# A change to a kernel

A Trainium2 kernel in raw Bass. Each change is traced through the code before it is run; then its result is given, and at the end why.

## The inputs

From the reference program:

~~~python
D_MODEL = 1024
BATCH = 1
SEQ = 1024
DEPTH = 1
DEC_BATCH = 1
DEC_SEQ = 64
PAST_LEN = 2048
CHUNK = 64
Q_BLOCK = 128
A_HEADS = 8
NOPE_DIM = 64
ROPE_DIM = 32
V_DIM = 64
Q_LORA = 384
KV_LORA = 256
ROPE_THETA = 10000.0
SM_SCALE = (NOPE_DIM + ROPE_DIM) ** -0.5
R_HEADS = 8
R_HEAD_DIM = 64
R_WIDTH = R_HEADS * R_HEAD_DIM
DECAY_LORA = 64
AAA_LORA = 64
GATE_LORA = 128
RW_COLS = 3 * R_WIDTH + DECAY_LORA + AAA_LORA + GATE_LORA
MLA_COLS = Q_LORA + KV_LORA + ROPE_DIM
IN_COLS = MLA_COLS + RW_COLS
D_MIX = A_HEADS * V_DIM + R_WIDTH
D_FF = -(-8 * D_MODEL // (3 * 256)) * 256
RMS_EPS = 1e-6
LNX_EPS = 64e-5
kernel_name = 'hybrid_mla_rwkv7_stream_step'
~~~

The reference program's inputs, by name, type and shape:

~~~text
x_prompt: float32 [1, 1024, 1024]
x_sample: float32 [1, 64, 1024]
c_prompt: float32 [1, 1024]
c_sample: float32 [1, 1024]
cache_ckv: float32 [1, 1, 2048, 256]
cache_krope: float32 [1, 1, 2048, 32]
state_wkv: float32 [1, 1, 8, 64, 64]
state_shift: float32 [1, 1, 1792]
ada_w: float32 [1, 1024, 6144]
ada_b: float32 [1, 6144]
norm_g: float32 [1, 4, 1024]
w_in: float32 [1, 1024, 2464]
q_norm_g: float32 [1, 384]
kv_norm_g: float32 [1, 256]
w_uq: float32 [1, 384, 768]
w_uk: float32 [1, 256, 8, 64]
w_uv: float32 [1, 256, 8, 64]
rw_mu: float32 [1, 1792]
rw_w0: float32 [1, 512]
rw_w2: float32 [1, 64, 512]
rw_a0: float32 [1, 512]
rw_a2: float32 [1, 64, 512]
rw_g2: float32 [1, 128, 512]
rw_kk: float32 [1, 512]
rw_ka: float32 [1, 512]
rw_rk: float32 [1, 8, 64]
lnx_g: float32 [1, 512]
lnx_b: float32 [1, 512]
w_out: float32 [1, 1024, 1024]
w_gate: float32 [1, 1024, 2816]
w_up: float32 [1, 1024, 2816]
w_down: float32 [1, 2816, 1024]
~~~

## The kernel

This version passes the check below. Parts that the changes do not touch are left out, as marked.

~~~python
from contextlib import ExitStack, contextmanager
import numpy as np
import concourse.bass as bass
from concourse import mybir
F32 = mybir.dt.float32
F32R = mybir.dt.float32r
ALU = mybir.AluOpType
ACT = mybir.ActivationFunctionType
AX_X = mybir.AxisListType.X
P = 128
D = 1024
KD = D // P
TP = 1024
TS = 64
T = TP + TS
PAST = 2048
C = 64
HEADS = 8
PAIRS = HEADS // 2
DH = 64
ROPE = 32
QL, KVL = 384, 256
KQ, KKV = QL // P, KVL // P
RW = 512
KR = RW // P
RW_TILES = 14
MLA_TILES = 6
DFF = 2816
GROUPS = DFF // (2 * P)
TM = T + 1
# ... lines 31 to 35 left out
CH = [(0, 364), (364, 364), (728, 360)]
CM = 363
LEVELS = 6
# ... lines 39 to 78 left out
class Steps:
    def __init__(self, eng, sem):
        self.eng, self.sem, self.base, self.n = eng, sem, 0, 0
    def mark(self, ins):
        ins.then_inc(self.sem, 1)
        self.n += 1
    def wait(self):
        self.eng.wait_ge(self.sem, self.base + self.n)
    def done(self, ins):
        self.mark(ins)
        self.wait()
# ... lines 90 to 98 left out
def build(nc, d):
    with ExitStack() as ctx:
        def sem(name):
            return ctx.enter_context(nc.semaphore(name))
        def place(start, *tensors):
            out = []
            for name, shape, *dt in tensors:
                out.append(nc.alloc_sbuf_tensor_at(name, shape, dt[0] if dt else F32, offset=start))
                start += -(-int(np.prod(shape[1:])) * 4 // 32) * 32
            return *out, start
        (con, vec, mod, gains, cs_c, omm, oma, sh_out, sm, krope, rstd, WA) = place(
# ... lines 110 to 114 left out
            ("krope", [P, T]), ("rstd", [P, T]))
        tile = [P, KD, P]
        wraw0, wraw1, whi0, whi1, wlo0, wlo1, R1 = place(
            WA, ("wraw0", tile), ("wraw1", tile), ("whi0", tile, F32R), ("whi1", tile, F32R), ("wlo0", tile, F32R), ("wlo1", tile, F32R))
        wraw, whi, wlo = [wraw0, wraw1], [whi0, whi1], [wlo0, wlo1]
        hhi, hlo, R2 = place(R1, ("hhi", [P, KD, T], F32R), ("hlo", [P, KD, T], F32R))
        END = nc.sbuf_usable_end
        sq = [P, 4, 364]
        x1, s0, s1, r0, r1, end = place(R2, ("x1", [P, KD, T]), ("sq1_0", sq), ("sq1_1", sq), ("mrow0", [P, P]), ("mrow1", [P, P]))
        sq1, mrow = [s0, s1], [r0, r1]
        assert end <= END
        *slab, end = place(R1, *((f"slab{u}", [P, KD, 512]) for u in range(EARLY)))
        assert end <= R2
        cq, ckv, raw0, raw1, mix, end = place(R2, ("cq", [P, KQ, T]), ("ckv", [P, KKV, T]), ("raw0", [P, TM + 1]), ("raw1", [P, TM + 1]),
                                              ("mix", [P, RW_TILES, TM]))
        raw = [raw0, raw1]
        assert end <= END
        RAW_AT = R2 + (KQ + KKV) * T * 4
        MIX_AT = RAW_AT + 2 * (-(-(TM + 1) * 4 // 32) * 32)
        lw, kk, bb, sqr, rn, w2a2, g2, end = place(R1, ("lw", [P, KR, TM]), ("kk", [P, KR, TM]), ("bb", [P, KR, TM]), ("sqr", [P, TM]),
                                                   ("rn", [P, TM]), ("w2a2", [P, RW]), ("g2", [P, RW]))
        assert end <= R2
        sl0, sl1, end = place(WA, ("sq_lat0", sq), ("sq_lat1", sq))
        sq_lat = [sl0, sl1]
        bn0, bn1, go0, go1, tmp, end = place(WA, ("bn0", [P, TM]), ("bn1", [P, TM]), ("go0", [P, TM]), ("go1", [P, TM]), ("tmp", [P, TM]))
        bonus, gout = [bn0, bn1], [go0, go1]
        assert end <= R1
        cum, pinc0, pneg, bk, ar0, vv, gm0, tt0, xt, bktm0, uv, st0, st1, rhs, end = place(
# ... lines 143 to 148 left out
        assert end <= R1
        gm1, end = place(WA - T * 4, ("gm1", [P, 2, PAIRS, 2 * C]))
        assert end <= WA
        nlev, tt1, end = place(RAW_AT, ("nlev", [P, LEVELS, PAIRS, C]), ("tt1", [P, 2, PAIRS, C]))
        assert end <= MIX_AT
        past, kt0, kt1, qt0, qt1, vt, aw, pinc1, end = place(
            R1, ("past", [P, KKV, PAST]), ("kt0", [P, KEYS]), ("kt1", [P, KEYS]), ("qt0", [P, T]), ("qt1", [P, T]), ("vt", [P, 25, P]), ("aw", [P, 1280]),
            ("pinc1", [P, PAIRS, C + 1]))
        kt, qt = [kt0, kt1], [qt0, qt1]
        assert end <= R2
        ci0, ci1, yb0, yb1, vz0, vz1, ar1, bktm1, pr0, pr1, pt0, pt1, rt0, rt1, end = place(
# ... lines 160 to 164 left out
        OATT_AT = (END - PAIRS * T * 4) // 32 * 32
        assert end <= OATT_AT
        oatt, _ = place(OATT_AT, ("oatt", [P, PAIRS, T]))
        yt, _ = place(R2, ("yt", [P, KR, T]))
        bon, gat, end = place(MIX_AT, ("bon", [P, KR, T]), ("gat", [P, KR, T]))
        assert end <= OATT_AT
        yn, ysq0, ysq1, LATE_AT = place(R1, ("yn", [P, KR, T]), ("ysq0", [P, T]), ("ysq1", [P, T]))
        ysq = [ysq0, ysq1]
        l0, l1, r0, r1, end = place(LATE_AT, ("late0", [P, KD, 512]), ("late1", [P, KD, 512]), ("mrow2", [P, P]), ("mrow3", [P, P]))
        late, late_row = [l0, l1], [r0, r1]
        assert end <= R2
        m1, x2, s0, s1, end = place(R2, ("m1", [P, KD, T]), ("x2", [P, KD, T]), ("sq2_0", sq), ("sq2_1", sq))
        sq2 = [s0, s1]
        assert end <= END
        acc, ahi, alo, draw, dhi0, dhi1, dlo0, dlo1, sil0, sil1, sil2, end = place(
            R2, ("acc", [P, KD, T]), ("ahi", [P, 4, T], F32R), ("alo", [P, 4, T], F32R), ("draw", [P, D]),
            ("dhi0", [P, D], F32R), ("dhi1", [P, D], F32R), ("dlo0", [P, D], F32R), ("dlo1", [P, D], F32R),
            ("sil0", [P, 364]), ("sil1", [P, 364]), ("sil2", [P, 364]))
# ... lines 183 to 189 stand in the diff
        ones = con[:, K_ONES:K_ONES + P]
        block64 = con[:, K_BLOCK:K_BLOCK + P]
        gmask = con[:, K_GMASK:K_GMASK + P]
        eye2 = con[:, K_EYE2:K_EYE2 + C]
        eps_rms = con[:, K_EPS:K_EPS + 1]
        eps_ln = con[:, K_EPS + 1:K_EPS + 2]
        zero = con[:, K_EPS + 2:K_EPS + 3]
        cs = con[:, K_CS:K_CS + T]
# ... lines 198 to 205 left out
        w_in_sem = [sem(f"w_loaded{u}") for u in range(2)]
        w_hi, w_lo = sem("w_hi"), sem("w_lo")
        out_ready = [sem(f"out_ready{u}") for u in range(2)]
        bank_free = [sem(f"bank_free{u}") for u in range(2)]
        sq_ready, sq_used = sem("sq_ready"), sem("sq_used")
# ... lines 211 to 239 left out
        qp_mm, qa_ev, qd_ev = sem("q_mm"), sem("q_nope_evicted"), sem("q_rope_evicted")
        vp_mm, v_ev = sem("v_mm"), sem("v_evicted")
        s_mm, nmax, p_exp, p_norm = sem("scores_ready"), sem("negmax_ready"), sem("exp_ready"), sem("probs_ready")
        t_mm, t_ev, o_mm, o_ev = sem("probs_t_ready"), sem("probs_t_evicted"), sem("out_heads_ready"), sem("out_evicted")
        osplit_hi, osplit_lo = sem("osplit_hi"), sem("osplit_lo")
        x2_in, x2_done, x2_out = sem("x2_in"), sem("x2_done"), sem("x2_out")
        acc_zero = sem("acc_zero")
        d_in, d_hi, d_lo, down_ready = sem("d_loaded"), sem("d_hi"), sem("d_lo"), sem("down_ready")
# ... lines 248 to 260 stand in the diff
            return [(a, n, 0)] if b <= TP else [(a, TP - a, 0), (TP, b - TP, 1)]
        def o_parts(h):
            return [(h[:, 0:KR, :], oatt[:, :, :]), (h[:, KR:KD, :], yt[:, :, :])]
        def load_weight(eng, m, u, first=False):
            if not first:
                eng.wait_ge(w_lo, 2 * m + u - 1)
            eng.dma_start(wraw[u][:, :, :].rearrange("p a b -> p (a b)"), d["w_tiles"][2 * m + u, :, :]).then_inc(w_in_sem[u], 16)
        def split_hi(act, m, u, first=False):
            act.wait_ge(w_in_sem[u], 16 * (m + 1))
            if not first:
                act.wait_ge(out_ready[u], 3 * m)
            nc.scalar.copy(whi[u][:, :, :], wraw[u][:, :, :]).then_inc(w_hi, 1)
        def split_lo(dve, m, u):
            dve.wait_ge(w_hi, 2 * m + u + 1)
            nc.vector.tensor_tensor(wlo[u][:, :, :], wraw[u][:, :, :], whi[u][:, :, :].bitcast(F32), ALU.subtract).then_inc(w_lo, 1)
        def project(pe, m, u, first=False, tokens=None):
            pe.wait_ge(w_lo, 2 * m + u + 1)
            for c, (a, n) in enumerate(CH):
                if tokens is not None:
# ... lines 280 to 283 left out
                for k in range(KD):
                    for w, x in ((whi, hhi), (whi, hlo), (wlo, hhi)):
                        mm = nc.tensor.matmul(out, w[u][:, k, :], x[:, k, a:a + n],
                                              start=(k == 0 and w is whi and x is hhi), stop=(k == KD - 1 and w is wlo))
                mm.then_inc(out_ready[u], 1)
        NORMS = {"n1": (KD, D), "q": (KQ, QL), "kv": (KKV, KVL), "m": (KD, D), "n2": (KD, D), "f": (KD, D)}
        pieces, first_piece, chunk_no = 0, {}, {}
        for r, (name, (k, _)) in enumerate(NORMS.items()):
            chunk_no[name] = 3 * r
            first_piece[name] = pieces
            pieces += 3 * (-(-k // 4))
        def norm_squares(act, name, src, sqbuf, c):
            k = NORMS[name][0]
            per = -(-k // 4)
            a, n = CH[c]
            for j in range(per):
                piece = first_piece[name] + c * per + j
                k0, k1 = 4 * j, min(4 * j + 4, k)
                if piece >= 2:
                    act.wait_ge(sq_used, piece - 1)
                nc.scalar.activation(sqbuf[piece % 2][:, 0:k1 - k0, 0:n], src[:, k0:k1, a:a + n], ACT.Square).then_inc(sq_ready, 1)
        def norm_sum(pe, name, sqbuf, c):
            k = NORMS[name][0]
            per = -(-k // 4)
            a, n = CH[c]
            q = chunk_no[name] + c
            if q >= 2:
                pe.wait_ge(root_ready, q - 1)
            for j in range(per):
                piece = first_piece[name] + c * per + j
                pe.wait_ge(sq_ready, piece + 1)
                for i in range(4 * j, min(4 * j + 4, k)):
                    mm = nc.tensor.matmul(ps[:, 6 + q % 2, 0:n], ones, sqbuf[piece % 2][:, i - 4 * j, 0:n], start=(i == 0), stop=(i == k - 1))
                mm.then_inc(sq_used, 1)
        def norm_root(act, name, c):
            k, width = NORMS[name]
            per = -(-k // 4)
            a, n = CH[c]
            q = chunk_no[name] + c
            act.wait_ge(sq_used, first_piece[name] + (c + 1) * per)
# ... lines 324 to 326 left out
            nc.scalar.activation(rstd[:, a:a + n], ps[:, 6 + q % 2, 0:n], ACT.Sqrt, bias=eps_rms, scale=1.0 / width).then_inc(root_ready, 1)
        def norm_recip(dve, name, c):
            a, n = CH[c]
            q = chunk_no[name] + c
            dve.wait_ge(root_ready, q + 1)
            nc.vector.reciprocal(rstd[:, a:a + n], rstd[:, a:a + n]).then_inc(rstd_ready, 1)
            dve.wait_ge(rstd_ready, q + 1)
# ... lines 334 to 340 left out
        def over_tiles(ap2, k):
            return ap2.unsqueeze(1).broadcast_to([P, k, ap2.shape[1]])
        def interleave(one, costs, other, steps_other):
            done, work = 0, 0
# ... lines 345 to 354 left out
        def _(sp):
# ... lines 356 to 371 left out
            sp.dma_start(d["shift"], sh_out[:, :, :].rearrange("p a b -> p (a b)")).then_inc(stored, 16)
            for u in range(2):
                sp.wait_ge(out_ready[u], 3 * OUT_M)
# ... lines 375 to 377 left out
            sp.dma_start(d["ckv_out"].rearrange("(k p) t -> p k t", p=P), ckv[:, :, :]).then_inc(stored, 16)
            sp.dma_start(d["krope_out"], krope[64:96, :]).then_inc(stored, 16)
# ... lines 380 to 383 left out
            def spill_row(name, j, row, signal):
                sp.dma_start(d[name][j, :, 0:TP], row[:, 0:TP]).then_inc(signal, 16)
                sp.dma_start(d[name][j, :, TP:T], row[:, SAMPLE_COL:TM]).then_inc(signal, 16)
# ... lines 387 to 418 left out
            for e in range(2):
                sp.dma_start(kt[e][64:96, T:KEYS], d["krope_t"]).then_inc(past_in, 16)
# ... lines 421 to 435 left out
            with sp.Fori(1, PAIRS - 1) as hp:
# ... lines 437 to 457 left out
            for u in range(2):
                load_weight(sp, OUT_M, u)
# ... lines 460 to 463 left out
            for c, (a, n) in enumerate(CH):
                sp.dma_start(x2[:, :, a:a + n], d["x_t"].rearrange("(k p) t -> p k t", p=P)[:, :, a:a + n]).then_inc(x2_in, 16)
            with sp.Fori(OUT_M + 1, FF_M) as m:
                for u in range(2):
                    load_weight(sp, m, u)
            for u in range(2):
                load_weight(sp, FF_M, u)
            for c, (a, n) in enumerate(CH):
                sp.wait_ge(x2_done, c + 1)
                sp.dma_start(d["x_mid"].rearrange("(k p) t -> p k t", p=P)[:, :, a:a + n], x2[:, :, a:a + n]).then_inc(x2_out, 16)
            sp.wait_ge(sq_used, first_piece["n2"] + 6)
            def load_down(g, u, first=False):
                if not first:
                    sp.wait_ge(d_lo, 2 * g + u)
                sp.dma_start(draw[:, :], d["w_down"][bass.ds((2 * g + u) * P, P), :]).then_inc(d_in, 16)
# ... lines 479 to 499 stand in the diff
            step = Steps(pool, g_step)
            start_at_one(pool, c_k, c_lev)
            for u in range(2):
                nc.gpsimd.memset(mrow[u][:, :], 0.0).then_inc(mrow_zero, 1)
            pool.wait_ge(lo_ready, 3)
            for u in range(2):
                nc.gpsimd.memset(raw[u][:, 0:1], 0.0).then_inc(raw_zero, 1)
            pool.wait_ge(scan_out, 16 * 2 * SF * KR)
# ... lines 508 to 514 left out
            def prepare(f, u):
# ... lines 516 to 518 left out
                for e in range(2):
                    r = slice(64 * e, 64 * e + 64)
                    k_half = bk[r, :, C * (1 - e):C * (1 - e) + C]
                    nc.gpsimd.tensor_tensor(k_half, cin[u][r, 4, :, :], pneg[r, :, :], ALU.mult).then_inc(c_k, 1)
            def slot_pool(s, u):
                if not isinstance(s, int) or s <= CHUNKS:
                    pool.wait_ge(c_gm, 2 * s + 2 + 1)
                    pool.wait_ge(c_xmm, LEVELS * s + 1)
                    for l in range(LEVELS):
                        for e in range(2):
                            r = slice(64 * e, 64 * e + 64)
                            lv = con[r, K_LEVEL + C * l:K_LEVEL + C * l + C].unsqueeze(1).broadcast_to([64, PAIRS, C])
                            nc.gpsimd.tensor_tensor(nlev[r, l, :, :], gm[u][r, e, :, 0:C], lv, ALU.mult).then_inc(c_lev, 1)
# ... lines 532 to 541 left out
            with pool.Fori(0, CHUNKS // 2 - 1) as s2:
# ... lines 543 to 551 left out
            nc.gpsimd.memset(acc[:, :, :], 0.0).then_inc(acc_zero, 1)
        @block.scalar
        def _(act):
# ... lines 555 to 559 left out
            def put_row(n, row, bank):
# ... lines 561 to 564 left out
                for j in range(4):
                    ins = nc.scalar.copy(row[n % 2][32 * j:32 * j + 2, :], ps[32 * j:32 * j + 2, bank + n % 2, 0:P])
                    if j < 3:
                        step.mark(ins)
                    else:
                        ins.then_inc(mrow_ready, 1)
            def modulation(n, bank):
                act.wait_ge(turned, n + 1)
                for j in range(4):
                    ins = nc.scalar.activation(mod[:, 4 * n + j, :], ps[:, bank, 8 * (n % 4) + 2 * j:8 * (n % 4) + 2 * j + 2], ACT.Identity,
# ... lines 575 to 577 left out
                ins.then_inc(mod_done, 1)
# ... lines 579 to 602 left out
            def put_chunks(u, m, place):
                for c in range(3):
                    act.wait_ge(out_ready[u], 3 * m + c + 1)
                    parts = place(c)
                    for j, (dst, a, n) in enumerate(parts):
                        ins = nc.scalar.copy(dst, ps[:, 3 * u + c, a:a + n])
                        if j == len(parts) - 1:
                            ins.then_inc(bank_free[u], 1)
# ... lines 611 to 625 left out
            def raw_place(u):
                def place(c):
                    a, n = CH[c]
                    if c < 2:
                        return [(raw[u][:, 1 + a:1 + a + n], 0, n)]
                    return [(raw[u][:, 1 + a:1 + TP], 0, TP - a), (raw[u][:, TM + 1 - TS:TM + 1], TP - a, TS)]
# ... lines 632 to 653 left out
            for u in range(2):
                act.wait_ge(out_ready[u], 3 * OUT_M)
# ... lines 656 to 674 left out
            for j in range(KR):
# ... lines 676 to 678 left out
                nc.scalar.activation(sqr[:, :], kk[:, j, :], ACT.Square).then_inc(kk_sq, 1)
# ... lines 680 to 685 left out
            for e in range(2):
                nc.scalar.copy(kt[e][64:96, 0:T], krope[64:96, :]).then_inc(krope_copied, 1)
# ... lines 688 to 700 left out
            def right_side(i):
                act.wait_ge(c_rmm, i + 1)
                nc.scalar.mul(rhs[:, :, :].rearrange("p a b -> p (a b)"), ps[:, WB + 1, 0:PAIRS * C], -1.0).then_inc(c_rev, 1)
# ... lines 704 to 755 left out
            def attend_scalar(hp):
# ... lines 757 to 760 left out
                for e in range(2):
                    for c, (a, n) in enumerate(CH):
                        l = 3 * e + c
                        act.wait_ge(qp_mm, 6 * hp + l + 1)
                        nc.scalar.mul(qt[e][0:64, a:a + n], ps[0:64, 4 + l % 2, 0:n], SCALE).then_inc(qa_ev, 1)
# ... lines 766 to 804 left out
            def y_squares(j):
# ... lines 806 to 808 left out
                nc.scalar.activation(ysq[j % 2][:, :], yt[:, j, :], ACT.Square).then_inc(ysq_done, 1)
# ... lines 810 to 815 left out
            for j in range(KR):
                act.wait_ge(var_mm, j + 1)
                for c, (a, n) in enumerate(CH):
                    ins = nc.scalar.activation(yn[:, j, a:a + n], ps[:, 3 + c, 0:n], ACT.Sqrt, bias=eps_ln, scale=1.0 / DH)
                    if c < 2:
                        step.mark(ins)
                ins.then_inc(y_root, 1)
# ... lines 823 to 831 left out
            split_hi(act, OUT_M, 0)
            split_hi(act, OUT_M, 1)
# ... lines 834 to 839 left out
            for n in range(KD):
                m, u = OUT_M + n // 2, n % 2
                put_chunks(u, m, lambda c: [(m1[:, n, CH[c][0]:CH[c][0] + CH[c][1]], 0, CH[c][1])])
                split_hi(act, m + 1, u)
            for u in range(2):
                act.wait_ge(bank_free[u], 3 * FF_M)
            for c in range(3):
                norm_squares(act, "m", m1, sq2, c)
                norm_root(act, "m", c)
            for c in range(3):
                act.wait_ge(x2_done, c + 1)
                norm_squares(act, "n2", x2, sq2, c)
# ... lines 852 to 854 left out
            def down_hi(g, u):
                act.wait_ge(d_in, 16 * (2 * g + u + 1))
                act.wait_ge(down_ready, 24 * g + 1)
                nc.scalar.copy(dhi[u][:, :], draw[:, :]).then_inc(d_hi, 1)
            def gate(g, slot, j, first=False, last=False):
                m = 2 * g + FF_M + j
                q = 6 * g + 3 * j
                for c, (a, n) in enumerate(CH):
                    act.wait_ge(out_ready[0], 3 * m + c + 1)
                    if not (first and j == 0):
                        act.wait_ge(act_lo, q + c - 2)
                    nc.scalar.activation(sil[c][:, 0:n], ps[:, c, 0:n], ACT.Silu).then_inc(sil_ready, 1)
                if not last:
                    split_hi(act, m + 1, 0)
                if not first:
                    act.wait_ge(down_ready, 24 * (g - 1) + 1)
                for c, (a, n) in enumerate(CH):
                    act.wait_ge(prod_ready, q + c + 1)
                    nc.scalar.copy(ahi[:, slot + j, a:a + n], sil[c][:, 0:n]).then_inc(act_hi, 1)
                if not last:
                    split_hi(act, m + 1, 1)
            act.wait_ge(x2_out, 48)
            gate(0, 0, 0, first=True)
            gate(0, 0, 1, first=True)
            def group(g, slot, last=False):
                gate(g, slot, 0)
                down_hi(g - 1, 0)
                down_hi(g - 1, 1)
                gate(g, slot, 1, last=last)
            with act.Fori(0, (GROUPS - 3) // 2) as it:
                group(2 * it + 1, 2)
# ... lines 886 to 896 stand in the diff
            step = Steps(dve, v_step)
            start_at_one(dve, c_gm, c_sev, o_ev, qd_ev, d_added)
            dve.wait_ge(vec_in, 16)
            dve.wait_ge(const_in, 16)
            step.mark(nc.vector.tensor_scalar(omm[:, :], vec[:, V_MU:V_MU + 14], -1.0, 1.0, ALU.mult, ALU.add))
            step.mark(nc.vector.tensor_scalar(oma[:, :], vec[:, V_KA:V_KA + 4], -1.0, 1.0, ALU.mult, ALU.add))
            def times_rstd(dst, src, c):
                a, n = CH[c]
                nc.vector.tensor_tensor(dst[:, :, a:a + n], src[:, :, a:a + n], over_tiles(rstd[:, a:a + n], KD), ALU.mult).then_inc(xn_ready, 1)
            def rest(src, c, count):
                a, n = CH[c]
                dve.wait_ge(hi_ready, count + 1)
                nc.vector.tensor_tensor(hlo[:, :, a:a + n], src[:, :, a:a + n], hhi[:, :, a:a + n].bitcast(F32), ALU.subtract).then_inc(lo_ready, 1)
            for c in range(3):
                norm_recip(dve, "n1", c)
                dve.wait_ge(x_in[c], 16)
                times_rstd(x1, x1, c)
            def gain(which, at0, plus, last=False):
                g = vec[:, V_NORM + 8 * which:V_NORM + 8 * which + 8].unsqueeze(2).broadcast_to([P, 8, 2])
                ins = nc.vector.scalar_tensor_tensor(out=gains[:, which, :, :], in0=mod[:, at0:at0 + 8, :], scalar=plus, in1=g,
                                                     op0=ALU.add, op1=ALU.mult)
                ins.then_inc(gains_done, 1)
            dve.wait_ge(mod_done, EARLY)
            gain(0, 8, 1.0)
            split_lo(dve, 0, 0)
            split_lo(dve, 0, 1)
            for c in range(3):
                rest(x1, c, c)
            for n in range(MLA_TILES):
                m, u = n // 2, n % 2
                split_lo(dve, m + 1, u)
                if n == MLA_TILES - 1:
                    dve.wait_ge(bank_free[u], 3 * m + 3)
                    step.mark(nc.vector.tensor_tensor(krope[64:96, :], mix[64:96, 12, 0:T], cs[64:96, :], ALU.mult))
                    step.done(nc.vector.tensor_tensor(mix[64:96, 13, 0:T], mix[96:128, 12, 0:T], cs[96:128, :], ALU.mult))
                    nc.vector.tensor_tensor(krope[64:96, :], krope[64:96, :], mix[64:96, 13, 0:T], ALU.add).then_inc(krope_put, 1)
                    dve.wait_ge(krope_put, 1)
            def shift_mix(j, u):
                dve.wait_ge(raw_ready, j + 1)
                m2 = mix[:, bass.ds(j, 1), :].rearrange("p a b -> p (a b)")
                nc.vector.scalar_tensor_tensor(out=m2, in0=raw[u][:, 1:TM + 1], scalar=omm[:, bass.ds(j, 1)], in1=m2,
                                               op0=ALU.mult, op1=ALU.add).then_inc(mix_done, 1)
            step.wait()
            for u in range(2):
                split_lo(dve, MLA_TILES // 2 + 1, u)
                shift_mix(u, u)
            with dve.Fori(0, RW_TILES // 2 - 2) as i:
                for u in range(2):
                    split_lo(dve, i + MLA_TILES // 2 + 2, u)
# ... lines 946 to 948 left out
            for name, src, k, v0 in (("q", cq, KQ, V_QG), ("kv", ckv, KKV, V_KVG)):
                for c, (a, n) in enumerate(CH):
                    norm_recip(dve, name, c)
                    dve.wait_ge(sq_used, first_piece[name] + c + 1)
                    for t in range(k):
                        ins = nc.vector.scalar_tensor_tensor(out=src[:, t, a:a + n], in0=src[:, t, a:a + n], scalar=vec[:, v0 + t:v0 + t + 1],
                                                             in1=rstd[:, a:a + n], op0=ALU.mult, op1=ALU.mult)
                        if t < k - 1:
                            step.mark(ins)
                        else:
                            ins.then_inc(qkv_norm, 1)
            thirds = lambda ap: ap.rearrange("p (c n) -> p c n", c=3)
            dve.wait_ge(mix_done, RW_TILES)
            for u in range(2):
                dve.wait_ge(out_ready[u], 3 * OUT_M)
            for j in range(KR):
                nc.vector.tensor_scalar(kk[:, j, :], mix[:, KR + j, :], vec[:, V_KK + j:V_KK + j + 1], None, ALU.mult).then_inc(kk_raw, 1)
# ... lines 966 to 972 left out
                nc.vector.scalar_tensor_tensor(out=bonus[j % 2][:, :], in0=mix[:, j, :], scalar=vec[:, V_RK + j:V_RK + j + 1], in1=mix[:, KR + j, :],
                                               op0=ALU.mult, op1=ALU.mult).then_inc(bonus_raw, 1)
# ... lines 975 to 979 left out
                nc.vector.tensor_tensor(bb[:, j, :], bb[:, j, :], kk[:, j, :], ALU.mult).then_inc(pre_done, 1)
                dve.wait_ge(bonus_mm, j + 1)
                nc.vector.tensor_tensor(thirds(bonus[j % 2][:, :]), ps[:, 3:6, 0:CM], thirds(mix[:, 2 * KR + j, :]), ALU.mult).then_inc(bonus_done, 1)
            def prepare_sums(f, u):
                dve.wait_ge(cin_in[u], 8 * f + 16 - 8 * u)
                dve.wait_ge(c_exp, f + 1)
                for p in range(PAIRS):
                    ins = nc.vector.tensor_tensor_scan(cum[:, p, 1:C + 1], ones[:, 0:C], cin[u][:, 0, p, :], 0.0, ALU.mult, ALU.add)
                    if p < PAIRS - 1:
                        step.mark(ins)
                    else:
                        ins.then_inc(c_cum, 1)
            def prepare_rows(f, u):
# ... lines 993 to 999 left out
                nc.vector.tensor_tensor(bk[64:128, :, C:2 * C], x[64:128, 2, :, :], pneg[64:128, :, :], ALU.mult).then_inc(c_ab, 1)
            def causal(j, u):
                dve.wait_ge(c_lev, 2 * LEVELS * j + 1)
                at_least(dve, c_ymm, j)
                for e in range(2):
                    dve.wait_ge(c_gmm, 2 * j + e + 1)
                    nc.vector.tensor_tensor(gm[u][:, e, :, :], ps[:, WB + e, :].rearrange("p (a b) -> p a b", a=PAIRS),
                                            gmask.unsqueeze(1).broadcast_to([P, PAIRS, P]), ALU.mult).then_inc(c_gm, 1)
            def invert_first(j, u):
# ... lines 1009 to 1013 left out
                nc.vector.tensor_tensor(tt[u][:, 1, :, :], ps[:, WB, 0:PAIRS * C].rearrange("p (a b) -> p a b", a=PAIRS), eye4, ALU.add).then_inc(c_tev, 1)
                step.wait()
            def invert_level(j, u, l):
# ... lines 1017 to 1020 left out
                nc.vector.tensor_tensor(t2, t2, ps[:, WB, 0:n * PAIRS * C], ALU.add).then_inc(c_tev, 1)
            def next_state(i, u, last):
# ... lines 1023 to 1026 left out
                nc.vector.tensor_tensor(st[:, :, :], st[:, :, :], pinc[u][:, :, C:C + 1].broadcast_to([P, PAIRS, DH]), ALU.mult).then_inc(c_sev, 1)
# ... lines 1028 to 1073 left out
            def job_norm(jb, hp):
# ... lines 1075 to 1079 left out
                nc.vector.tensor_scalar(probs[u][r, 0:n], probs[u][r, 0:n], sm[r, 2, u:u + 1], None, ALU.mult).then_inc(p_norm, 1)
# ... lines 1081 to 1084 left out
            def attend_vector(hp):
# ... lines 1086 to 1089 left out
                for e in range(2):
                    for c, (a, n) in enumerate(CH):
# ... lines 1092 to 1098 left out
                        nc.vector.tensor_tensor(qt[e][64:96, a:a + n], rtmp[0][64:96, 0:n], rtmp[1][64:96, 0:n], ALU.add).then_inc(qd_ev, 1)
# ... lines 1100 to 1125 left out
            for j in range(KR):
                for c, (a, n) in enumerate(CH):
                    dve.wait_ge(mean_mm, 3 * j + c + 1)
                    ins = nc.vector.scalar_tensor_tensor(out=yt[:, j, a:a + n], in0=ps[:, c, 0:n], scalar=-1.0 / DH, in1=yt[:, j, a:a + n],
                                                         op0=ALU.mult, op1=ALU.add)
                    if c < 2:
                        step.mark(ins)
                ins.then_inc(yc_done, 1)
            step.wait()
            dve.wait_ge(yc_done, KR)
            for j in range(KR):
                dve.wait_ge(y_root, j + 1)
                step.done(nc.vector.reciprocal(yn[:, j, :], yn[:, j, :]))
                dve.wait_ge(ysq_done, j + 1)
                nc.vector.tensor_tensor(yt[:, j, :], yt[:, j, :], yn[:, j, :], ALU.mult).then_inc(y_norm, 1)
            dve.wait_ge(bg_back, 32)
            for j in range(KR):
                dve.wait_ge(y_affine, j + 1)
                step.done(nc.vector.tensor_tensor(yt[:, j, :], yt[:, j, :], bon[:, j, :], ALU.add))
                nc.vector.tensor_tensor(yt[:, j, :], yt[:, j, :], gat[:, j, :], ALU.mult).then_inc(rw_done, 1)
# ... lines 1146 to 1151 left out
            for i, (dst, src) in enumerate(o_parts(hlo)):
# ... lines 1153 to 1155 left out
            split_lo(dve, OUT_M, 0)
            split_lo(dve, OUT_M, 1)
            for n in range(KD):
                split_lo(dve, OUT_M + 1 + n // 2, n % 2)
            def residual(dst, src, which, c, signal):
                parts = [(k, b, w, s) for k in range(KD) for b, w, s in segments(c)]
                for i, (k, b, w, s) in enumerate(parts):
                    ins = nc.vector.scalar_tensor_tensor(out=dst[:, k, b:b + w], in0=src[:, k, b:b + w], scalar=gains[:, which, k, s:s + 1],
                                                         in1=dst[:, k, b:b + w], op0=ALU.mult, op1=ALU.add)
                    if i < len(parts) - 1:
                        step.mark(ins)
                    else:
                        ins.then_inc(signal, 1)
            dve.wait_ge(x2_in, 48)
            for c, (a, n) in enumerate(CH):
                norm_recip(dve, "m", c)
                step.done(nc.vector.tensor_tensor(m1[:, :, a:a + n], m1[:, :, a:a + n], over_tiles(rstd[:, a:a + n], KD), ALU.mult))
                residual(x2, m1, 1, c, x2_done)
            step.wait()
            dve.wait_ge(x2_done, 3)
            for c in range(3):
                norm_recip(dve, "n2", c)
                times_rstd(m1, x2, c)
            for c in range(3):
                rest(m1, c, 3 + c)
# ... lines 1181 to 1187 stand in the diff
                    split_lo(dve, m + 1, 0)
                for c, (a, n) in enumerate(CH):
# ... lines 1190 to 1213 stand in the diff
            with dve.Fori(0, (GROUPS - 3) // 2) as it:
                group(2 * it + 1, 2)
# ... lines 1216 to 1232 stand in the diff
                pe.sem_inc(waited, 1)
            start_at_one(pe, c_tr, c_xmm, c_ymm, c_smm, c_tmm, c_umm, t_mm, o_mm, down_ready)
            pe.wait_ge(const_in, 16)
            def ada(n, source, filled, bank):
                pe.wait_ge(filled, 16 * ((n - EARLY) // 2 + 1 if n >= EARLY else 1))
                if n % EARLY >= 2:
                    pe.wait_ge(mrow_ready, n - 1)
                for k in range(KD):
                    for j in range(4):
                        mm = nc.tensor.matmul(ps[32 * j:32 * j + 2, bank + n % 2, 0:P], cs_c[:, k, :], source[:, k, P * j:P * j + P],
                                              start=(k == 0), stop=(k == KD - 1))
# ... lines 1244 to 1251 left out
            for n in range(EARLY):
                if n < 3:
                    norm_sum(pe, "n1", sq1, n)
# ... lines 1255 to 1261 left out
            with pe.Fori(1, OUT_M) as m:
# ... lines 1263 to 1266 left out
            for name in ("q", "kv"):
                for c in range(3):
                    norm_sum(pe, name, sq_lat, c)
# ... lines 1270 to 1525 left out
            for j in range(KR):
# ... lines 1527 to 1529 left out
                for c, (a, n) in enumerate(CH):
# ... lines 1531 to 1537 left out
            with pe.Fori(OUT_M, FF_M) as m:
                for u in range(2):
                    project(pe, m, u)
            for name in ("m", "n2"):
                for c in range(3):
                    norm_sum(pe, name, sq2, c)
            def down(g, slot, first=False):
                pe.wait_ge(d_lo, 2 * g + 2)
                pe.wait_ge(act_lo, 6 * g + 6)
                for x in range(24):
                    k, (a, n) = x // 3, CH[x % 3]
                    if not (first and x < 2):
                        pe.wait_ge(d_added, 24 * g + x - 1 + 1)
                    for u in range(2):
                        for w, y in ((dhi, ahi), (dhi, alo), (dlo, ahi)):
                            mm = nc.tensor.matmul(ps[:, 6 + x % 2, 0:n], w[u][:, P * k:P * k + P], y[:, slot + u, a:a + n],
                                                  start=(u == 0 and w is dhi and y is ahi), stop=(u == 1 and w is dlo))
                    mm.then_inc(down_ready, 1)
            pe.wait_ge(lo_ready, 6)
            def group(g, slot):
# ... lines 1558 to 1560 left out
            def ff_project(g, j, u):
                m = 2 * g + FF_M + j
                pe.wait_ge(w_lo, 2 * m + u + 1)
                for c, (a, n) in enumerate(CH):
                    pe.wait_ge((sil_ready, prod_ready)[u], 6 * g + 3 * j + c - 2)
                    products(m, u, c)
            def products(m, u, c):
                a, n = CH[c]
                for k in range(KD):
                    for w, x in ((whi, hhi), (whi, hlo), (wlo, hhi)):
                        mm = nc.tensor.matmul(ps[:, 3 * u + c, 0:n], w[u][:, k, :], x[:, k, a:a + n],
                                              start=(k == 0 and w is whi and x is hhi), stop=(k == KD - 1 and w is wlo))
                mm.then_inc(out_ready[u], 1)
            for u in range(2):
                pe.wait_ge(bank_free[u], 3 * FF_M)
                pe.wait_ge(w_lo, 2 * FF_M + u + 1)
                for c in range(3):
                    products(FF_M, u, c)
            for u in range(2):
                ff_project(0, 1, u)
            group(1, 2)
            down(0, 0, first=True)
            with pe.Fori(0, (GROUPS - 3) // 2) as it:
                group(2 * it + 2, 0)
                down(2 * it + 1, 2)
                group(2 * it + 3, 2)
# ... lines 1587 to 1595 stand in the diff
    t[:, K_ONES:K_ONES + P] = 1.0
    half = np.arange(P) // 64
    t[:, K_BLOCK:K_BLOCK + P] = half[:, None] == half[None, :]
    s, tok = (np.arange(P) % C)[:, None], np.arange(C)[None, :]
    t[:, K_GMASK:K_GMASK + C] = s < tok
    t[:, K_GMASK + C:K_GMASK + 2 * C] = s <= tok
    for l in range(LEVELS):
        m = 2 ** l
        t[:, K_LEVEL + C * l:K_LEVEL + C * l + C] = -1.0 * ((s // (2 * m) == tok // (2 * m)) & (s // m % 2 == 0) & (tok // m % 2 == 1))
# ... lines 1605 to 1614 left out
def kernel(**inputs):
# ... lines 1616 to 1618 left out
    def columns(v):
        return np.reshape(v, (-1, P)).T
    def tiles(w):
        return np.reshape(w, (KD, P, -1, P)).transpose(2, 1, 0, 3).reshape(-1, P, KD * P)
# ... lines 1623 to 1630 left out
    gate_up = np.stack([gate, up], axis=1).reshape(-1, P, KD * P)
# ... lines 1632 to 1636 left out
    c2 = np.stack([x["c_prompt"][0].reshape(KD, P), x["c_sample"][0].reshape(KD, P)]).transpose(2, 1, 0).reshape(P, 2 * KD)
    vectors = np.concatenate([columns(x[n][0]) for n in ("norm_g", "q_norm_g", "kv_norm_g", "rw_mu", "rw_w0", "rw_a0", "rw_kk", "rw_ka",
                                                       "rw_rk", "lnx_g", "lnx_b", "ada_b")] + [c2, columns(x["state_shift"][0, 0])], axis=1)
    arrays = {
        "table": shape_table(),
        "vectors": vectors,
        "x_t": np.concatenate([x["x_prompt"][0], x["x_sample"][0]]).T,
# ... lines 1644 to 1648 left out
        "w_down": x["w_down"][0],
        "ckv_t": x["cache_ckv"][0, 0].T,
        "krope_t": x["cache_krope"][0, 0].T,
        "state0": x["state_wkv"][0, 0].reshape(PAIRS, 2, DH, DH).transpose(1, 3, 0, 2).reshape(P, PAIRS * DH),
    }
    outs = {"y": (D, T), "ckv_out": (KVL, T), "krope_out": (ROPE, T), "wkv": (2, P, PAIRS * DH), "shift": (P, 2 * RW_TILES)}
# ... lines 1655 to 1661 left out
    for name, shape in {"scan": (CHUNKS + 1, P, SF, PAIRS, C), "y_chunks": (CHUNKS + 1, P, PAIRS * C),
                        "bonus_rows": (KR, P, T), "gate_rows": (KR, P, T)}.items():
# ... lines 1664 to 1673 left out
~~~

## The check

Each version is built for the chip and then run in the instruction-level simulator with its race detector on. The run must end, and the outputs must be finite and agree with the reference within bounds. A version can fail by a data race, a semaphore race, a deadlock, NaN or inf, wrong values, a read of memory that it has not written, or a refusal by the build. The simulator fills memory that was never written with NaN and refuses most reads of bytes that still belong to an earlier tile.

## Change 1, to the kernel above

~~~diff
--- before.py
+++ after.py
@@ -183,7 +183,8 @@
         dhi, dlo, sil = [dhi0, dhi1], [dlo0, dlo1], [sil0, sil1, sil2]
         assert end <= END
         x3, _ = place(R1, ("x3", [P, KD, T]))
-        s0, s1, _ = place(R2 + KD * T * 4, ("sq3_0", sq), ("sq3_1", sq))
+        s0, s1, end = place(R1 + KD * T * 4, ("sq3_0", sq), ("sq3_1", sq))
+        assert end <= R2
         sq3 = [s0, s1]
         ps = ctx.enter_context(nc.psum_tensor("ps", [P, 8, 512], F32))
         ident = con[:, K_IDENT:K_IDENT + P]
@@ -248,13 +249,13 @@
         d_added = sem("down_added")
         sil_ready, act_hi, act_lo, prod_ready = sem("silu_ready"), sem("act_hi"), sem("act_lo"), sem("product_ready")
         krope_copied = sem("krope_copied")
-        x3_in, y_done, stored = sem("x3_in"), sem("y_done"), sem("stored")
+        x3_in, scaled, y_done, stored = sem("x3_in"), sem("scaled"), sem("y_done"), sem("stored")
         def start_at_one(eng, *sems):
             for x in sems:
                 eng.sem_inc(x, 1)
         OUT_M = (MLA_TILES + RW_TILES) // 2
         FF_M = OUT_M + KD // 2
-        A_TILES = 2 * FF_M + 4 * GROUPS
+        END_M = FF_M + 2 * GROUPS
         def segments(c):
             a, n = CH[c]
             b = a + n
@@ -479,21 +480,30 @@
             load_weight(sp, FF_M + 1, 0)
             load_weight(sp, FF_M + 1, 1)
             load_down(0, 0, first=True)
-            with sp.Fori(1, GROUPS) as g:
+            with sp.Fori(1, GROUPS - 1) as g:
                 for j in range(2):
                     for u in range(2):
                         load_weight(sp, 2 * g + FF_M + j, u)
                 load_down(g - 1, 1)
                 load_down(g, 0)
-            load_down(GROUPS - 1, 1)
-            for u in range(2):
-                sp.wait_ge(out_ready[u], 3 * (FF_M + 2 * GROUPS))
+            for j in range(2):
+                for u in range(2):
+                    load_weight(sp, END_M - 2 + j, u)
+            load_down(GROUPS - 2, 1)
+            for u in range(2):
+                sp.wait_ge(w_lo, 2 * END_M + u - 1)
+                sp.dma_start(wraw[u][:, :, :].rearrange("p a b -> p (a b)"),
+                             d["w_down"][(2 * GROUPS - 2 + u) * P:(2 * GROUPS - 1 + u) * P, :]).then_inc(w_in_sem[u], 16)
+            for u in range(2):
+                sp.wait_ge(out_ready[u], 3 * END_M)
             sp.wait_ge(x2_out, 48)
             sp.dma_start(x3[:, :, :], d["x_mid"].rearrange("(k p) t -> p k t", p=P)).then_inc(x3_in, 16)
             for c, (a, n) in enumerate(CH):
-                sp.wait_ge(y_done, c + 1)
-                sp.dma_start(d["y"].rearrange("(k p) t -> p k t", p=P)[:, :, a:a + n], x3[:, :, a:a + n]).then_inc(stored, 16)
-            sp.wait_ge(stored, 16 * 6)
+                for j in range(2):
+                    sp.wait_ge(y_done, 2 * c + j + 1)
+                    sp.dma_start(d["y"].rearrange("(k p) t -> p k t", p=P)[:, 4 * j:4 * j + 4, a:a + n],
+                                 x3[:, 4 * j:4 * j + 4, a:a + n]).then_inc(stored, 16)
+            sp.wait_ge(stored, 16 * 9)
             sp.wait_ge(state_out, 32)
         @block.gpsimd
         def _(pool):
@@ -886,11 +896,22 @@
                 group(2 * it + 2, 0)
             group(GROUPS - 2, 2)
             group(GROUPS - 1, 0, last=True)
-            down_hi(GROUPS - 1, 0)
-            down_hi(GROUPS - 1, 1)
-            act.wait_ge(d_added, 24 * GROUPS + 1)
-            for c in range(3):
-                norm_squares(act, "f", acc, sq3, c)
+            for u in range(2):
+                split_hi(act, END_M, u)
+            for c, (a, n) in enumerate(CH):
+                for j in range(2):
+                    piece = first_piece["f"] + 2 * c + j
+                    act.wait_ge(sq_used, piece - 1)
+                    act.wait_ge(d_added, 24 * (GROUPS - 1) + 8 * c + 4 * j + 5)
+                    nc.scalar.activation(sq3[piece % 2][:, 0:4, 0:n], acc[:, 4 * j:4 * j + 4, a:a + n], ACT.Square).then_inc(sq_ready, 1)
+                act.wait_ge(sq_ready, first_piece["f"] + 2 * c + 2)
+                parts = [(k, b, w, s) for k in range(KD) for b, w, s in segments(c)]
+                for i, (k, b, w, s) in enumerate(parts):
+                    ins = nc.scalar.mul(acc[:, k, b:b + w], acc[:, k, b:b + w], gains[:, 3, k, s:s + 1])
+                    if i < len(parts) - 1:
+                        step.mark(ins)
+                    else:
+                        ins.then_inc(scaled, 1)
                 norm_root(act, "f", c)
         @block.vector
         def _(dve):
@@ -1181,7 +1202,7 @@
             def down_lo(g, u):
                 dve.wait_ge(d_hi, 2 * g + u + 1)
                 nc.vector.tensor_tensor(dlo[u][:, :], draw[:, :], dhi[u][:, :].bitcast(F32), ALU.subtract).then_inc(d_lo, 1)
-            def product(g, slot, j, last=False):
+            def product(g, slot, j, last=False, adding=None):
                 m = 2 * g + FF_M + j
                 q = 6 * g + 3 * j
                 if not last:
@@ -1190,24 +1211,30 @@
                     dve.wait_ge(sil_ready, q + c + 1)
                     dve.wait_ge(out_ready[1], 3 * m + c + 1)
                     nc.vector.tensor_tensor(sil[c][:, 0:n], sil[c][:, 0:n], ps[:, 3 + c, 0:n], ALU.mult).then_inc(prod_ready, 1)
-                for c, (a, n) in enumerate(CH):
+                    if c == 2 and adding is not None:
+                        add_down(adding, 0)
                     dve.wait_ge(act_hi, q + c + 1)
                     nc.vector.tensor_tensor(alo[:, slot + j, a:a + n], sil[c][:, 0:n], ahi[:, slot + j, a:a + n].bitcast(F32),
                                             ALU.subtract).then_inc(act_lo, 1)
-                if not last:
+                if adding is None:
                     split_lo(dve, m + 1, 1)
-            def add_down(g):
-                for x in range(24):
-                    k, (a, n) = x // 3, CH[x % 3]
-                    dve.wait_ge(down_ready, 24 * g + x + 1 + 1)
-                    nc.vector.tensor_tensor(acc[:, k, a:a + n], acc[:, k, a:a + n], ps[:, 6 + x % 2, 0:n], ALU.add).then_inc(d_added, 1)
+            def add_down(g, x):
+                k, (a, n) = x // 3, CH[x % 3]
+                dve.wait_ge(down_ready, 24 * g + x + 1 + 1)
+                if x == 0:
+                    dve.wait_ge(d_added, 24 * g + 1)
+                nc.vector.tensor_tensor(acc[:, k, a:a + n], acc[:, k, a:a + n], ps[:, 6 + x % 2, 0:n], ALU.add).then_inc(d_added, 1)
             def group(g, slot, last=False):
                 product(g, slot, 0)
                 down_lo(g - 1, 0)
                 down_lo(g - 1, 1)
-                product(g, slot, 1, last=last)
-                dve.wait_ge(d_added, 24 * (g - 1) + 1)
-                add_down(g - 1)
+                product(g, slot, 1, last=last, adding=g - 1)
+                for x in range(1, 24):
+                    add_down(g - 1, x)
+                    if last and x == 4:
+                        split_lo(dve, END_M, 0)
+                    if x == 8:
+                        split_lo(dve, 2 * g + FF_M + 2, 1)
             dve.wait_ge(acc_zero, 1)
             product(0, 0, 0)
             product(0, 0, 1)
@@ -1216,17 +1243,28 @@
                 group(2 * it + 2, 0)
             group(GROUPS - 2, 2)
             group(GROUPS - 1, 0, last=True)
-            down_lo(GROUPS - 1, 0)
-            down_lo(GROUPS - 1, 1)
+            def add_last(x):
+                c, k = x // 8, x % 8
+                a, n = CH[c]
+                dve.wait_ge(down_ready, 24 * (GROUPS - 1) + x + 1 + 1)
+                nc.vector.tensor_tensor(acc[:, k, a:a + n], acc[:, k, a:a + n], ps[:, x % 6, 0:n], ALU.add).then_inc(d_added, 1)
+            def finish(c):
+                a, n = CH[c]
+                norm_recip(dve, "f", c)
+                dve.wait_ge(scaled, c + 1)
+                for j in range(2):
+                    h = slice(4 * j, 4 * j + 4)
+                    step.done(nc.vector.tensor_tensor(acc[:, h, a:a + n], acc[:, h, a:a + n], over_tiles(rstd[:, a:a + n], 4), ALU.mult))
+                    nc.vector.tensor_tensor(x3[:, h, a:a + n], x3[:, h, a:a + n], acc[:, h, a:a + n], ALU.add).then_inc(y_done, 1)
             dve.wait_ge(d_added, 24 * (GROUPS - 1) + 1)
-            add_down(GROUPS - 1)
-            dve.wait_ge(d_added, 24 * GROUPS + 1)
+            for x in range(16):
+                add_last(x)
             dve.wait_ge(x3_in, 16)
-            for c, (a, n) in enumerate(CH):
-                norm_recip(dve, "f", c)
-                dve.wait_ge(sq_used, first_piece["f"] + 2 * c + 2)
-                step.done(nc.vector.tensor_tensor(acc[:, :, a:a + n], acc[:, :, a:a + n], over_tiles(rstd[:, a:a + n], KD), ALU.mult))
-                residual(x3, acc, 3, c, y_done)
+            finish(0)
+            for x in range(16, 24):
+                add_last(x)
+            finish(1)
+            finish(2)
         @block.tensor
         def _(pe):
             def before_small():
@@ -1587,9 +1625,26 @@
                 down(2 * it + 2, 0)
             group(GROUPS - 1, 0)
             down(GROUPS - 2, 2)
-            down(GROUPS - 1, 0)
-            for c in range(3):
-                norm_sum(pe, "f", sq3, c)
+            pe.wait_ge(w_lo, 2 * END_M + 2)
+            pe.wait_ge(act_lo, 6 * GROUPS)
+            pe.wait_ge(sil_ready, 6 * GROUPS)
+            pe.wait_ge(prod_ready, 6 * GROUPS)
+            for x in range(24):
+                c, k = x // 8, x % 8
+                a, n = CH[c]
+                if x >= 6:
+                    pe.wait_ge(d_added, 24 * (GROUPS - 1) + x - 4)
+                for u in range(2):
+                    for w, y in ((whi, ahi), (whi, alo), (wlo, ahi)):
+                        mm = nc.tensor.matmul(ps[:, x % 6, 0:n], w[u][:, k, :], y[:, u, a:a + n],
+                                              start=(u == 0 and w is whi and y is ahi), stop=(u == 1 and w is wlo))
+                mm.then_inc(down_ready, 1)
+                if x == 11:
+                    pe.wait_ge(d_added, 24 * (GROUPS - 1) + 1)
+                    norm_sum(pe, "f", sq3, 0)
+                if x == 19:
+                    norm_sum(pe, "f", sq3, 1)
+            norm_sum(pe, "f", sq3, 2)
 def shape_table():
     t = np.zeros((P, K_ALL), np.float32)
     t[:, K_IDENT:K_IDENT + P] = np.eye(P)
~~~

### Trace

1. Hunks in order.
- `sq3` moves from `R2 + KD*T*4` to `R1 + KD*T*4`, behind `x3`.
- New semaphore `scaled`; `END_M` replaces `A_TILES`.
- SP: last group peeled; the last two `w_down` row blocks go to `wraw[u]` on `w_in_sem`; six `y` stores; `stored` target 16*9.
- ACT: `split_hi(act, END_M, u)`; squares of `acc` into `sq3` on `d_added`; `acc` times `gains`.
- DVE `product`, `add_down`, `group`: `alo` merged into the product loop; `add_down` per x; `split_lo` of u=1 moved.
- DVE tail: `add_last` on banks x%6, `finish`.
- PE tail: 24 jobs from `whi`/`wlo` into banks x%6; `norm_sum` "f" on banks 6/7.

2. Numbers: GROUPS = 11, OUT_M = 10, FF_M = 14, END_M = 36. `first_piece["f"]` = 6+3+3+6+6 = 24; `chunk_no["f"]` = 15. `d_added` and `down_ready` start at one; after job x of group g each reads 24g+x+2.

3. Space. `x3` takes 8*1088*4 = 34816 bytes; `hhi`+`hlo` span 69632. Two `sq` take 2*5824 = 11648; 46464 <= 69632, the assert holds. `sq3` overlays `hlo`. Are the last `hlo` reads over? On PE they are `products` of m=35, before the tail matmuls. ACT's first square waits `d_added` >= 245, which follows `down_ready` >= 245 from the fourth tail job. The Trainium skill, TensorE page, states matmuls start and end in program order, so this closes. DVE's `hlo` writes (`rest`) precede those products through `lo_ready` >= 6.

4. SP. Loop g=1..9 loads m=16..33, `load_down(0,1)` to `load_down(9,0)`. The peeled part loads m=34, 35, then `load_down(9,1)`. `d_in` reaches 16*20, matching `down_hi(9,1)`. The new load waits `w_lo` >= 71+u, which is `split_lo(35,u)` (2*35+u+1), the last reader of `wraw[u]`. Rows 2560:2688 and 2688:2816, 1024 columns into 8*128. `wraw[u][:, k, :]` equals columns P*k..P*k+P, as `dhi` was sliced. It is load 37 per slot; `split_hi(36)` waits 16*37. `stored`: shift, ckv, krope plus six = 9; before, 3+3 = 6.

5. `w_lo` counting order. Does deferring `split_lo(m+1,1)` swap increments? In group g: `product(g,0)` gives (2g+15,0), (2g+15,1); `product(g,1)` gives (2g+16,0), and x=8 gives (2g+16,1). For g=10: (35,0), (35,1), then (36,0) at x=4 and (36,1) at x=8, reaching 73, 74. Order 2m+u+1 is kept; PE waits 74. `product(0,0,1)` has `adding=None` and splits in place.

6. `wlo` overwrite at m=36: `split_lo` waits `w_hi` >= 73+u; `split_hi` waited `out_ready[u]` >= 108, the end of products m=35. Both `whi[u]` and `wlo[u]` readers are done.

7. Deadlock in the merged loop? DVE now waits `act_hi` q+1 before product c=1. ACT's gate issues three Silus (needing `out_ready[0]` and `act_lo` q+c-2 of the previous gate), `split_hi(m+1,0)` (load waits `split_lo(m,0)`, issued earlier on DVE), `down_ready` >= 24(g-1)+1, then copy c=0 on `prod_ready` q+1. That `down_ready` value is the end of `down(g-2)`, whose last job needs `d_added` 24(g-2)+23, supplied in DVE group g-1. Nothing needs product c=1. The `alo` write into a slot is ordered after `down(g-2)` through `act_hi`.

8. `add_down(g-1,0)` inside `product(g,1)` at c=2 waits `down_ready` >= 24(g-1)+2. PE issues `down(g-1)` after its `group(g)`, whose body is left out (1558 to 1560). `down(g-1)` needs `d_lo` >= 2g (issued earlier in the DVE group), `act_lo` >= 6g (previous group), `d_added` >= 24(g-1). PE's products (g,1,u=1,c) need `prod_ready` 6g+1+c, from j=0. All are available before this point.

9. The deferred split: x=8 waits `w_hi` from ACT's `split_hi(m+1,1)`, which follows copy c=2 and needs a load waiting `split_lo(m,1)`, done in `product(g,0)`. PE needs it only in `group(g+1)`, after `down(g-1)`; jobs up to 9 run without it, and later jobs wait on DVE, which waits only on ACT and SP. For g=10 SP first passes `load_down(9,1)` (`d_lo` >= 19, early in DVE group 10). ACT reaches `split_hi(36,u)` right after the last gate. No cycle.

10. `acc` read-modify-write across groups on DVE: `if x == 0: dve.wait_ge(d_added, 24*g+1)` covers the whole previous group; the tail has the same wait at 241. `acc_zero` is waited before everything.

11. Tail PSUM. Banks 0..2 were read by Silu (`sil_ready` >= 66), banks 3..5 by products (`prod_ready` >= 66); both are waited. Reuse: job x>=6 waits 240+x-4; `add_last(x-6)` yields 240+(x-6)+2, the same value. x=6 waits 242, x=23 waits 259. `add_last(x)` waits 240+x+2, its own job. `ahi`/`alo` slot 0,1 belong to group 10 (slot 0), covered by `act_lo` >= 66.

12. Banks 6/7. q=15 uses bank 7, q=16 bank 6, q=17 bank 7. DVE's last reads are `add_down(9,22/23)`; PE waits `d_added` >= 241 before the first `norm_sum`. q=17 waits `root_ready` >= 16, ACT's read of bank 7 for q=15. Root 15 reading bank 7 beside q=16 writing bank 6 is a different bank.

13. Squares. Piece (c,j) reads k=4j..4j+3, last job x=8c+4j+3, value 240+8c+4j+5: exact. (0,0) 245, (2,1) 265, the final count. `sq_used` >= piece-1 frees the buffer of piece-2. Concurrent DVE adds touch other k or other columns of `acc`.

14. ACT scaling overwrites `acc` after its own squares: `act.wait_ge(sq_ready, 24+2c+2)` closes it. Parts are disjoint; `scaled` rides on the last, on a queue the Trainium skill, PSUM page, calls strict FIFO, the pattern `residual` used with `step.mark`. ACT has `step` (used in `put_row`). The scale is an fp32 [P,1] SBUF pointer, which the Trainium skill, ScalarE page, allows for scale. The write of `gains[:,3]` is left out; ACT's later waits on `d_added` and `prod_ready` follow DVE's earlier work.

15. Tail liveness. PE after x=11 needs pieces 24, 25: `d_added` 249, from `add_last(7)`, which needs job 7. DVE adds 0..15, then `finish(0)` needs root 15 and `scaled` 1, both available after that sum. PE x=16..19 need `add_last(13)` at most; `norm_sum` 1 needs 257 (`add_last(15)`) and `root_ready` >= 15. x=22 needs `add_last(16)`, after `finish(0)`, which does not depend on it. The `x3` load waits `out_ready` 108. Lines 324 to 326 of `norm_root` are left out; `rstd_ready` counts rise in chunk order.

16. `finish`. `norm_recip` waits its reciprocal; `scaled` c+1 orders ACT's writes; `step.done` orders multiply before add. y = x3 + acc*gain*rstd, the earlier value with factors commuted. `segments(2)` splits at 1024 for prompt and sample gains. `y_done` 2c+j+1 matches each store's half; `x3` halves are disjoint. DVE's `step` count was last synchronised by `step.wait()`, and no marks occur inside the loop.

17. No certain fault appears. The riskiest new access is the tail's PSUM writing beside earlier readers, closed by the waits on `sil_ready`, `prod_ready`, 240+x-4 and `d_added` >= 241. The remaining risk is ordering of ACT's scaling parts under the detector. The version should pass.

Verdict before the run: it passes the check (chance of passing: 80 in 100).

### Result

The version passed the check. It also gave the right result on a Trainium2 chip.

## Why change 1 passed

A near version failed with a data race:

~~~text
RaceCondition: Single-core race (core 0)
WRITE(sq3_0_162) without proper synchronization with prior op READ(ahi_151) which is PE instruction #11678, but this WRITE is only synchronized with PE instructions through #11663.
Prior Instruction I-14503 :  PE Matmult out=[dt.float32@ps_set:[[4096, 128], [1, 364]]] in=[dt.float32r@ahi_151_set:[[4352, 128], [1, 364]], dt.float32r@wlo0_64_set+768:[[1024, 128], [1, 128]]] start_tensor_calc=False stop_tensor_calc=False tile_size=(128, 128) tile_position=(0, 0) 
[cut]
~~~

From that version to this one:

~~~diff
--- before.py
+++ after.py
@@ -184,5 +184,6 @@
         assert end <= END
         x3, _ = place(R1, ("x3", [P, KD, T]))
-        s0, s1, _ = place(R2 + KD * T * 4, ("sq3_0", sq), ("sq3_1", sq))
+        s0, s1, end = place(R1 + KD * T * 4, ("sq3_0", sq), ("sq3_1", sq))
+        assert end <= R2
         sq3 = [s0, s1]
         ps = ctx.enter_context(nc.psum_tensor("ps", [P, 8, 512], F32))
@@ -904,4 +905,5 @@
                     act.wait_ge(d_added, 24 * (GROUPS - 1) + 8 * c + 4 * j + 5)
                     nc.scalar.activation(sq3[piece % 2][:, 0:4, 0:n], acc[:, 4 * j:4 * j + 4, a:a + n], ACT.Square).then_inc(sq_ready, 1)
+                act.wait_ge(sq_ready, first_piece["f"] + 2 * c + 2)
                 parts = [(k, b, w, s) for k in range(KD) for b, w, s in segments(c)]
                 for i, (k, b, w, s) in enumerate(parts):
~~~

The most fragile place is where `sq3` lives. The change starts the "f" squares while PE is still running the tail matmuls, which read `ahi` and `alo`. The old address, `place(R2 + KD * T * 4, ...)`, is where `ahi` begins, directly behind `acc`. Before the change, `act.wait_ge(d_added, 24 * GROUPS + 1)` held every square until all down jobs had ended.

The first square now waits only for `d_added` >= 245, that is tail jobs 0 to 3. The near version kept the old address, and its message names the pair: `WRITE(sq3_0_162)` against `READ(ahi_151)`, a PE matmul with `wlo0`, synchronized "through #11663" while the read is #11678.

The rule comes from the message: a write must be synchronized with earlier reads of the same bytes. The line that keeps it is `place(R1 + KD * T * 4, ("sq3_0", sq), ("sq3_1", sq))`. It puts 11648 bytes over `hlo`, whose last readers, the products of m=35, precede tail job 3 in PE's matmul order.

The second differing line, `act.wait_ge(sq_ready, first_piece["f"] + 2 * c + 2)`, keeps ACT's scaling from overwriting `acc` before its squares have finished reading. The message does not name that pair; removing this wait alone is not run.

The trace in hindsight. Step 3 decided it: it placed `sq3` over `hlo` and ordered the first square (`d_added` >= 245) after the last `hlo` reads. It never asked why `sq3` had to leave the `ahi` bytes, and step 17 ranked the PSUM tail as riskiest, whereas the near version broke on `sq3` against `ahi`. Step 14 found the second differing wait.

Step 9 is off by one: job x of `down` waits for the add of job x-2, and the deferred `split_lo` follows `add_down(g - 1, 8)`, so jobs up to 10, not 9, run without it. Its conclusion of no cycle stands.

Steps 8, 14 and 15 rested on left-out lines: PE's `group` body, the write of `gains[:,3]`, the middle of `norm_root`. The pass settles these for the detector, and also step 17's doubt about ACT's scaling parts.

To carry over. When a change starts a stage earlier so that it overlaps the previous one, list which tensors its scratch buffers overlay by address, and check that the new, earlier wait still follows the last reader of those bytes. Check likewise that an added in-place write follows the same engine's earlier reads through a wait.
